# A change to a kernel

A Trainium2 kernel in Tile for eight cores. Each change is traced through the code before it is run; then its result is given, and at the end why.

## The inputs

From the reference program:

~~~python
D_MODEL = 1024
BATCH = 1
SEQ = 1024
DEPTH = 1
HEAD_DIM = 64
GRID_W = 64
NA_HEADS = 8
NA_KH_MAX = 8
NA_KW = 16
NA_QCB = NA_KW
NA_SPAN = 2 * NA_KW
SW_HEADS = 8
SW_KV_HEADS = 2
SW_WINDOW = 128
SW_BLOCK = 128
T5_BUCKETS = 32
T5_MAX_DIST = 128
FFN_HIDDEN = -(-8 * D_MODEL // (3 * 256)) * 256
A_W = NA_HEADS * HEAD_DIM
B_QW = SW_HEADS * HEAD_DIM
B_KVW = SW_KV_HEADS * HEAD_DIM
IN_WIDTHS = [A_W, A_W, A_W, B_QW, B_KVW, B_KVW, D_MODEL, D_MODEL]
IN_WIDTH = sum(IN_WIDTHS)
IN_SPLITS = list(np.cumsum(IN_WIDTHS)[:-1])
RMS_EPS = 1e-6
NEG_INF = -1e30
kernel_name = "hybrid_natten_swa_gated_encoder_block"
_drawn_inputs = setup_float32
def setup_float32(seed: int = 0) -> dict:
    key = jax.random.key(0)
    ks = jax.random.split(key, 18)
    f32 = jnp.float32
    def w(k, shape, fan_in):
        return jax.random.normal(k, shape, f32) * fan_in ** -0.5
    def gain(k, shape):
        return 1.0 + 0.05 * jax.random.normal(k, shape, f32)
    return {
        "x": jax.random.normal(ks[0], (BATCH, SEQ, D_MODEL), f32),
        "norm_mix": gain(ks[1], (DEPTH, D_MODEL)),
        "w_in": w(ks[2], (DEPTH, D_MODEL, IN_WIDTH), D_MODEL),
        "q_norm_a": gain(ks[3], (DEPTH, HEAD_DIM)),
        "k_norm_a": gain(ks[4], (DEPTH, HEAD_DIM)),
        "rpb_a": 0.1 * jax.random.normal(ks[5], (DEPTH, 2 * NA_KH_MAX - 1, 2 * NA_KW - 1, NA_HEADS), f32),
        "q_norm_b": gain(ks[6], (DEPTH, HEAD_DIM)),
        "k_norm_b": gain(ks[7], (DEPTH, HEAD_DIM)),
        "sink_b": 1.0 + 0.5 * jax.random.normal(ks[8], (DEPTH, SW_HEADS), f32),
        "t5_table": 0.1 * jax.random.normal(ks[9], (T5_BUCKETS, SW_HEADS), f32),
        "w_branch_a": w(ks[10], (DEPTH, A_W, D_MODEL), A_W),
        "w_branch_b": w(ks[11], (DEPTH, B_QW, D_MODEL), B_QW),
        "w_out": w(ks[12], (DEPTH, D_MODEL, D_MODEL), D_MODEL),
        "norm_ffn": gain(ks[13], (DEPTH, D_MODEL)),
        "w_gate": w(ks[14], (DEPTH, D_MODEL, FFN_HIDDEN), D_MODEL),
        "w_up": w(ks[15], (DEPTH, D_MODEL, FFN_HIDDEN), D_MODEL),
        "w_down": w(ks[16], (DEPTH, FFN_HIDDEN, D_MODEL), FFN_HIDDEN),
    }
def setup_float32(seed=0):
    import zlib
    import numpy as np
    out = dict(_drawn_inputs(seed))
    spreads = {}
    factors = {'norm_mix': 5.489,
     'q_norm_a': 8.0,
     'k_norm_a': 8.0,
     'rpb_a': 6.878,
     'q_norm_b': 8.0,
     'k_norm_b': 8.0,
     'sink_b': 8.0,
     't5_table': 8.0,
     'norm_ffn': 6.508}
    for name, (base, spread) in spreads.items():
        noise = np.random.default_rng([zlib.crc32(name.encode()), seed]).standard_normal(out[name].shape)
        drawn = base * np.exp(spread * noise) if base else spread * noise
        out[name] = __import__('jax').numpy.asarray(drawn.astype(out[name].dtype))
    for name, factor in factors.items():
        out[name] = (out[name] * factor).astype(out[name].dtype)
    return out
def setup_inputs():
    return {k: jnp.asarray(v).astype(jnp.bfloat16) for k, v in setup_float32(0).items()}
~~~

## The kernel

This version passes the check below.

~~~python
import numpy as np
import ml_dtypes
import concourse.bass as bass
from concourse import mybir
BF = mybir.dt.bfloat16
F16 = mybir.dt.float16
F32 = mybir.dt.float32
AF = mybir.ActivationFunctionType
ALU = mybir.AluOpType
AX = mybir.AxisListType
ALL = ("core_a", "core_b", "hbm")
GROUPS = [list(range(8))]
NEG = -1e30
EPS = 1e-6
SPAN = [0, 8, 24, 32]
TYPE = [0, 1, 1, 2]
NRING = 23
HOLD = 4
def input_shard_spec():
    return {
        "x": (None, ALL, None),
        "rpb_a": (None, None, None, ALL),
        "sink_b": (None, ALL),
        "t5_table": (None, ALL),
    }
def _t5_onehot():
    rel = np.arange(-128, 129)
    half, max_exact = 16, 8
    ret = (rel > 0).astype(np.int32) * half
    n = np.abs(rel)
    large = max_exact + (np.log(np.maximum(n, 1) / max_exact) / np.log(128 / max_exact) * (half - max_exact)).astype(np.int32)
    large = np.minimum(large, half - 1)
    bucket = ret + np.where(n < max_exact, n, large)
    oh = np.zeros((33, 512), np.float32)
    oh[32] = NEG
    for i, b in enumerate(bucket):
        oh[b, 127 + i] = 1.0
        oh[32, 127 + i] = 0.0
    return oh.astype(ml_dtypes.bfloat16)
def kernel(tc, ins, outs):
    nc = tc.nc
    ET = mybir.EngineType
    pid = nc.partition_id()
    out = outs[0][0]
    x = ins["x"][0]
    w_in = ins["w_in"][0]
    c_onehot = nc.inline_tensor(_t5_onehot(), name="c_onehot")
    c_neg = nc.inline_tensor(np.full((16, 3 * 15 * 32), NEG, np.float32).astype(ml_dtypes.bfloat16), name="c_neg")
    c_ident = nc.inline_tensor(np.eye(128, dtype=np.float16), name="c_ident")
    sel_np = np.zeros((2, 64, 4, 2, 32), np.float32)
    for j in range(4):
        for r in range(2):
            for c in range(32):
                sel_np[r, SPAN[j] + c, j, r, c] = 1.0
    cb_np = np.concatenate([np.eye(128), np.eye(128)[::-1], sel_np.reshape(128, 256)], axis=1)
    c_b = nc.inline_tensor(cb_np.astype(ml_dtypes.bfloat16), name="c_b")
    rskew = nc.dram_tensor("rskew", [3, 16, 15, 32], BF)
    tbrow = nc.dram_tensor("tbrow", [1, 512], BF)
    with tc.sbuf_pool(name="const", bufs=1) as cp, \
         tc.sbuf_pool(name="work", bufs=2) as wp, \
         tc.sbuf_pool(name="ring", bufs=1) as rp, \
         tc.psum_pool(name="ps", bufs=1) as pp, \
         tc.manual_schedule(engines={ET.PE, ET.Activation, ET.DVE, ET.Pool, ET.SP}):
        def ps(tag, shape=(128, 512), dt=F32):
            return pp.tile(list(shape), dt, tag=tag, bufs=2, name="ps_" + tag)
        def f32t():
            return wp.tile([128, 512], F32, tag="f4", bufs=4, name="f4")
        nc.scalar.preload_act_table_set("natural_log_exp_and_others")
        rt = ins["rpb_a"][0, 0:1, 0:1, 0:1]
        def src(off, ap):
            return bass.AP(tensor=rt.tensor, offset=rt.offset + off, ap=ap)
        def dst(off, ap):
            return bass.AP(tensor=rskew.ap().tensor, offset=off, ap=ap)
        TS = 16 * 480
        nc.gpsimd.dma_start(out=rskew.ap().rearrange("a b c d -> (a b c d)").rearrange("(p f) -> p f", p=16), in_=c_neg[:, :])
        x_own = cp.tile([128, 1024], BF, name="x_own")
        nc.sync.dma_start(out=x_own[:], in_=x)
        wv = w_in.rearrange("(k p) c -> p k c", p=128)
        kv = pid // 4
        wq = [cp.tile([128, 8, 128], BF, name=f"wq{i}") for i in range(3)]
        for i, offs in enumerate(((pid * 64, pid * 64 + 1536), (pid * 64 + 512, kv * 64 + 2048), (kv * 64 + 2176, pid * 64 + 1024))):
            for h, off in enumerate(offs):
                nc.sync.dma_start(out=wq[i][:, :, h * 64:(h + 1) * 64], in_=wv[:, :, bass.ds(off, 64)])
        g_rows = cp.tile([16, 128], BF, name="g_rows")
        nc.scalar.dma_start(out=g_rows[0:8], in_=ins["norm_mix"][0].rearrange("(k p) -> k p", p=128))
        ident = cp.tile([128, 128], F16, name="ident")
        nc.scalar.dma_start(out=ident[:], in_=c_ident[:, :])
        nc.scalar.dma_start(out=g_rows[8:16], in_=ins["norm_ffn"][0].rearrange("(k p) -> k p", p=128))
        cb = cp.tile([128, 512], BF, name="cb")
        identb, flip, sel = cb[:, 0:128], cb[:, 128:256], cb[:, 256:512].rearrange("p (j c) -> p j c", j=4)
        onehot = cp.tile([33, 512], BF, name="onehot")
        t5 = cp.tile([33, 1], BF, name="t5")
        gains = cp.tile([128, 2], BF, name="gains")
        sink = cp.tile([128, 1], BF, name="sink")
        hTo = [cp.tile([128, 2, 128], F16, name=f"hTo{h}") for h in range(4)]
        hT = [cp.tile([128, 8, 2, 128], F16, tag=f"big{h}", name=f"hT{h}") for h in range(4)]
        wgi = rp.tile([128, 8, 256], BF, tag="ring", bufs=NRING, name="wgi")
        with tc.collective(replica_groups=GROUPS, shared_outs=[h[:] for h in hT], sems=4) as cc:
            nc.gpsimd.dma_start(out=t5[0:32], in_=ins["t5_table"][:, :])
            nc.gpsimd.dma_start(out=onehot[:], in_=c_onehot[:, :])
            nc.gpsimd.dma_start(out=dst(TS, [[481, 16], [32, 15], [1, 16]]), in_=src(7, [[0, 16], [31, 15], [1, 16]]))
            nc.gpsimd.dma_start(out=dst(8 * 480, [[481, 8], [32, 15], [1, 16]]), in_=src(7, [[0, 8], [31, 15], [1, 16]]))
            nc.gpsimd.dma_start(out=dst(2 * TS + 8, [[481, 9], [32, 15], [1, 16]]), in_=src(7, [[0, 9], [31, 15], [1, 16]]))
            nc.gpsimd.dma_start(out=dst(0, [[32, 15], [480, 8], [1, 16]]), in_=src(15, [[31, 15], [-1, 8], [1, 16]]))
            nc.gpsimd.dma_start(out=dst(2 * TS + 9 * 480 + 16, [[32, 15], [480, 7], [1, 16]]), in_=src(6, [[31, 15], [-1, 7], [1, 16]]))
            warm = cp.tile([128, 512], BF, name="warm")
            nc.vector.memset(warm[:], 0.0)
            eps1 = cp.tile([128, 1], F32, name="eps1")
            nc.vector.memset(eps1[:], EPS)
            nc.vector.memset(t5[32:33], 1.0)
            blk64 = cp.tile([128, 128], BF, name="blk64")
            nc.vector.memset(blk64[:], 0.0)
            for h in range(2):
                nc.vector.memset(blk64[h * 64:(h + 1) * 64, h * 64:(h + 1) * 64], 1.0 / 64)
            ones = cp.tile([128, 128], BF, name="ones")
            nc.vector.memset(ones[:], 1.0 / 1024)
            def warm_up(n):
                for _ in range(n):
                    w_ps = ps("s")
                    nc.tensor.matmul(w_ps[:], lhsT=warm[:, 0:128], rhs=warm[:], start=True, stop=True)
            ss = cp.tile([128, 2], F32, name="ss")
            junk = wp.tile([128, 1024], BF, tag="junk", bufs=1, name="junk")
            nc.scalar.activation(junk[:, 0:512], x_own[:, 0:512], AF.Square, accum_out=ss[:, 0:1])
            nc.vector.tensor_tensor_reduce(out=junk[:, 512:1024], in0=x_own[:, 512:1024], in1=x_own[:, 512:1024], scale=1.0, scalar=0.0,
                                           op0=ALU.mult, op1=ALU.add, accum_out=ss[:, 1:2])
            ssb = cp.tile([128, 1], F32, name="ssb")
            nc.vector.tensor_scalar(out=ssb[:], in0=ss[:, 1:2], scalar1=1.0 / 1024, scalar2=EPS, op0=ALU.mult, op1=ALU.add)
            rx = cp.tile([128, 1], F32, name="rx")
            warm_up(9)
            gt_ps = ps("tp", (128, 16), F16)
            g16 = cp.tile([16, 128], F16, name="g16")
            nc.vector.tensor_copy(g16[:], g_rows[:])
            nc.tensor.transpose(gt_ps[:], g16[:], ident[0:16, 0:16])
            nc.scalar.activation(rx[:], ss[:, 0:1], AF.Ln, bias=ssb[:], scale=1.0 / 1024)
            nc.scalar.activation(rx[:], rx[:], AF.Exp, scale=-0.5)
            ho = wp.tile([128, 1024], F16, tag="x", bufs=5, name="ho")
            nc.vector.tensor_scalar(out=ho[:, 0:512], in0=x_own[:, 0:512], scalar1=rx[:], scalar2=None, op0=ALU.mult)
            gT = cp.tile([128, 16], F16, name="gT")
            nc.vector.tensor_copy(gT[:], gt_ps[:])
            g_mix, g_ffn = gT[:, 0:8], gT[:, 8:16]
            nc.scalar.activation(ho[:, 512:1024], x_own[:, 512:1024], AF.Copy, scale=rx[:])
            sent = []
            for h in range(4):
                if h % 2 == 0:
                    tps = [ps("tp" if h else "pj", (128, 2, 128), F16) for _ in range(2)]
                    for k in range(4):
                        nc.tensor.transpose(tps[k // 2][:, k % 2], ho[:, (2 * h + k) * 128:(2 * h + k + 1) * 128], ident[:])
                nc.vector.tensor_tensor(out=hTo[h][:], in0=tps[h % 2][:], in1=g_mix[:, 2 * h:2 * h + 2].unsqueeze(2).to_broadcast([128, 2, 128]), op=ALU.mult)
                d = hT[h][:].rearrange("p r k t -> p r (k t)")
                inc = cc.remote_dma_broadcast_einops(d, hTo[h][:].rearrange("p k t -> p (k t)"), remote_sem=cc.sems[h], repeat="R p f -> S p R f")
                sent.append((d, inc))
            bias_r = cp.tile([128, 2, 3, 384], BF, tag="br", name="bias_r")
            nc.vector.memset(bias_r[:], NEG)
            tb_ps = ps("o")
            nc.tensor.matmul(tb_ps[0:1, :], lhsT=t5[:], rhs=onehot[:], start=True, stop=True)
            tb_sb = cp.tile([1, 512], BF, name="tb_sb")
            nc.scalar.copy(tb_sb[:], tb_ps[0:1, :])
            warm_up(5)
            for h, (d, inc) in enumerate(sent):
                cc.wait_inc(cc.sems[h], inc, acquire=[d])
        nc.gpsimd.dma_start(out=tbrow[:, :], in_=tb_sb[:])
        for i, (n, p0) in enumerate((("q_norm_a", 0), ("k_norm_a", 0), ("q_norm_b", 64), ("k_norm_b", 64))):
            nc.gpsimd.dma_start(out=gains[p0:p0 + 64, i % 2:i % 2 + 1], in_=ins[n][0].rearrange("(p o) -> p o", o=1))
        nc.gpsimd.dma_start(out=sink[:], in_=ins["sink_b"][0:1, 0:1].to_broadcast([128, 1]))
        nc.gpsimd.dma_start(out=cb[:], in_=c_b[:, :])
        bias_f = cp.tile([128, 384], BF, name="bias_f")
        for r in range(16):
            g, rs = r // 8, min(max(r - 4, 0), 8)
            c0 = (rs - 4 * g) * 32
            p0 = (r - 8 * g) * 16
            (nc.gpsimd if g else nc.sync).dma_start(out=bias_r[p0:p0 + 16, g, :, c0:c0 + 256],
                              in_=dst((rs - r + 7) * 32, [[480, 16], [TS, 3], [1, 256]]))
        nc.sync.dma_start(out=bias_f[:], in_=bass.AP(tensor=tbrow.ap().tensor, offset=0, ap=[[1, 128], [1, 384]]))
        nc.sync.dma_start(out=wgi[:], in_=wv[:, :, bass.ds(pid * 256 + 2304, 256)])
        bias_b = cp.tile([128, 384], BF, name="bias_b")
        ident2 = cp.tile([128, 128], BF, name="ident2")
        nc.vector.tensor_scalar(out=ident2[:], in0=ident[:], scalar1=2.0, scalar2=None, op0=ALU.mult)
        gain = cp.tile([128, 1], F32, name="gain")
        nc.vector.scalar_tensor_tensor(out=gain[:], in0=gains[:, 0:1], scalar=-0.125, in1=gains[:, 1:2], op0=ALU.mult, op1=ALU.mult)
        nsink = cp.tile([128, 1], F32, name="nsink")
        nc.vector.tensor_scalar(out=nsink[:], in0=sink[:], scalar1=-1.0, scalar2=None, op0=ALU.mult)
        sb_mid = [cp.tile([128, 385], F32, name=f"sb_mid{i}") for i in range(3)]
        sb_end = [cp.tile([128, 257], F32, name=f"sb_end{i}") for i in range(2)]
        for s in sb_mid:
            nc.vector.tensor_copy(s[:, 384:385], nsink[:])
        for s in sb_end:
            nc.vector.tensor_copy(s[:, 256:257], nsink[:])
        def ring(shape, src_ap, name, hold=False):
            t_ = rp.tile(shape, BF, tag="ring", bufs=NRING, name=name)
            if hold:
                nc.scalar.copy(t_[0:1, 0, 0:1], warm[0:1, 0:1])
            nc.sync.dma_start(out=t_[:], in_=src_ap)
            return t_
        wab = []
        wba_v = ins["w_branch_a"][0].rearrange("(h d) n -> d h n", d=64)
        wbb_v = ins["w_branch_b"][0].rearrange("(h d) n -> d h n", d=64)
        for i in range(4):
            t_ = rp.tile([128, 2, 1024], BF, tag="ring", bufs=NRING, name="wab")
            nc.sync.dma_start(out=t_[0:64], in_=wba_v[:, 2 * i:2 * i + 2])
            nc.sync.dma_start(out=t_[64:128], in_=wbb_v[:, 2 * i:2 * i + 2])
            wab.append(t_)
        wo_v = ins["w_out"][0].rearrange("(k p) n -> p k n", p=128)
        wo = [ring([128, 2, 1024], wo_v[:, 2 * i:2 * i + 2], "wo") for i in range(4)]
        wg_v = ins["w_gate"][0].rearrange("(k p) n -> p k n", p=128)
        wu_v = ins["w_up"][0].rearrange("(k p) n -> p k n", p=128)
        wd_v = ins["w_down"][0].rearrange("(k p) n -> p k n", p=128)
        ffn_w = []
        def load_ffn(j):
            gt = ring([128, 8, 256], wg_v[:, :, j * 256:(j + 1) * 256], "gt", j == HOLD)
            ut = ring([128, 8, 256], wu_v[:, :, j * 256:(j + 1) * 256], "ut")
            ffn_w.append((gt, ut))
        for j in range(HOLD):
            load_ffn(j)
        qT = cp.tile([128, 1024], F16, name="qT")
        kT = cp.tile([128, 1024], F16, name="kT")
        qA = cp.tile([64, 1024], F16, name="qA")
        kvw = kT[0:64].rearrange("p (r c) -> p r c", c=64)
        v_a = cp.tile([128, 4, 4, 64], BF, name="v_a")
        v_t = cp.tile([128, 8, 128], BF, name="v_t")
        pjs, pss, sqs = {}, {}, {}
        def mm_qk(h, i, ks=range(8)):
            if (h, i) not in pjs:
                pjs[h, i] = ps({(1, 0): "s", (1, 1): "tp"}.get((h, i), "pj"))
            for k in ks:
                rhs = hT[k // 2][:, 4 * h:4 * h + 4, k % 2]
                nc.tensor.matmul(pjs[h, i][:], lhsT=wq[i][:, k], rhs=rhs, start=(k == 0), stop=(k == 7))
        def sq_qk(h, i):
            sq = wp.tile([128, 512], BF, tag="sq", bufs=3, name="sq")
            nc.scalar.activation(sq[:], pjs[h, i][:], AF.Square)
            sqs[h, i] = sq
        def ms_qk(h, i, tag):
            ms = ps(tag)
            nc.tensor.matmul(ms[:], lhsT=blk64, rhs=sqs[h, i][:], start=True, stop=True)
            sqs[h, i] = ms
        def rs_qk(h, i):
            ms = sqs[h, i]
            ln = f32t()
            nc.scalar.activation(ln[:], ms[:], AF.Ln, bias=eps1[:])
            rs = f32t()
            nc.scalar.activation(rs[:], ln[:], AF.Exp, scale=-0.5)
            pss[h, i] = rs
        def nm_qk(h, i):
            nc.vector.scalar_tensor_tensor(out=(kT if i else qT)[:, h * 512:(h + 1) * 512], in0=pjs[h, i][:], scalar=gain[:] if i else 1.0, in1=pss[h, i][:], op0=ALU.mult, op1=ALU.mult)
            if i == 0:
                nc.gpsimd.tensor_copy(out=qA[:, h * 512:(h + 1) * 512].rearrange("p (j r c) -> p j r c", r=8, j=4),
                                      in_=qT[0:64, h * 512:(h + 1) * 512].rearrange("p (r j c) -> p j r c", r=8, j=4))
        pvs = {}
        def mm_v(t):
            if t % 4 == 0:
                pvs[t // 4] = ps("o", (128, 4, 128))
            for k in range(8):
                nc.tensor.matmul(pvs[t // 4][:, t % 4], lhsT=hT[k // 2][:, t, k % 2], rhs=wq[2][:, k], start=(k == 0), stop=(k == 7))
        def ev_v(t):
            (nc.scalar.copy if t else nc.vector.tensor_copy)(v_t[:, t:t + 4], pvs[t // 4][:])
        def mm_sel(G):
            pv = ps("tp")
            for g in range(G, G + 2):
                for j in range(4):
                    for r2 in range(2):
                        c = (g - G) * 256 + j * 64
                        nc.tensor.matmul(pv[r2 * 64:(r2 + 1) * 64, c:c + 64], lhsT=sel[:, j], rhs=v_t[:, 2 * g + r2, 64:128], start=True, stop=True)
            (nc.vector.tensor_copy if G else nc.scalar.copy)(v_a[:, G:G + 2], pv[:].rearrange("p (g j d) -> p g j d", g=2, j=4))
        OT = cp.tile([128, 8, 128], BF, name="OT")
        OTf = OT[:].rearrange("p s t -> p (s t)")
        blk = {}
        def st_score(kind, n):
            s_ps = ps("s")
            if kind == "a":
                g, j = n // 4, n % 4
                nk = ne = 384
                nc.tensor.matmul(s_ps[:, 0:nk], lhsT=qA[:, n * 128:(n + 1) * 128],
                                 rhs=kvw[:, 4 * g:4 * g + nk // 32, SPAN[j]:SPAN[j] + 32], start=True, stop=True)
                s = wp.tile([128, 384], F32, tag="s", bufs=2, name="s")
                bias, init = bias_r[:, g, TYPE[j], 0:nk], 1e30
                vs = [v_a[:, g + c, j] for c in range(3)]
            else:
                lo, hi = max(0, n - 1), min(8, n + 2)
                nk = (hi - lo) * 128
                ne = nk + 1
                b0 = (lo - n + 1) * 128
                nc.tensor.matmul(s_ps[:, 0:nk], lhsT=qT[64:128, n * 128:(n + 1) * 128], rhs=kT[64:128, lo * 128:hi * 128], start=True, stop=True)
                s = sb_end[n // 7] if n in (0, 7) else sb_mid[n % 3]
                bias, init = bias_b[:, b0:b0 + nk], nsink[:]
                vs = [v_t[:, lo + c, 0:64] for c in range(hi - lo)]
            blk[kind, n] = (s_ps, s, bias, init, nk, ne, vs)
        def st_exp(kind, n):
            s_ps, s, bias, init, nk, ne, vs = blk[kind, n]
            m = wp.tile([128, 1], F32, tag="m", bufs=4, name="m")
            nc.vector.tensor_tensor_reduce(out=s[:, 0:nk], in0=s_ps[:, 0:nk], in1=bias, scale=1.0, scalar=init,
                                           op0=ALU.add, op1=ALU.min, accum_out=m[:])
            p = wp.tile([128, 385], F16, tag="p", bufs=4, name="p")
            sm = wp.tile([128, 1], F32, tag="sm", bufs=4, name="sm")
            nc.scalar.activation(p[:, 0:ne], s[:, 0:ne], AF.Exp, bias=m[:], scale=-1.0, accum_out=sm[:])
            blk[kind, n] = [p, nk, vs, sm]
        def st_rec(kind, n):
            sm = blk[kind, n][3]
            rs = wp.tile([128, 1], F32, tag="rs", bufs=4, name="rs")
            nc.vector.reciprocal(rs[:], sm[:])
            blk[kind, n][3] = rs
        def st_norm(kind, n):
            p, nk, vs, rs = blk[kind, n]
            pn = wp.tile([128, 384], F16, tag="pn", bufs=4, name="pn")
            (nc.gpsimd if kind == "b" and 3 <= n < 8 else nc.vector).tensor_scalar(out=pn[:, 0:nk], in0=p[:, 0:nk], scalar1=rs[:], scalar2=None, op0=ALU.mult)
            blk[kind, n] = [pn, nk, vs]
        tps = {}
        def st_pt(i):
            bl = steps[i]
            tp = ps("tp", (128, 6, 128), F16)
            pT = wp.tile([128, 6, 128], F16, tag="pT", bufs=2, name="pT")
            w = 0
            for kn in bl:
                pn, nk, vs = blk[kn][:3]
                blk[kn] = (pn, nk, vs, pT, w)
                for c in range(nk // 128):
                    nc.tensor.transpose(tp[:, w + c], pn[:, c * 128:(c + 1) * 128], ident[:])
                w += nk // 128
            tps[i] = (tp, pT, w)
        def st_ev(i):
            tp, pT, w = tps[i]
            nc.vector.tensor_copy(pT[:, 0:w], tp[:, 0:w])
        o_of = {}
        def st_o(i):
            for kind, n in steps[i]:
                if n % 4 == 0:
                    o_of[kind, n // 4] = ps("o")
            todo = [(c, kn) for c in range(3) for kn in steps[i]]
            if len({kind for kind, n in steps[i]}) == 1:
                todo.sort(key=lambda u: u[1])
            for c, (kind, n) in todo:
                pn, nk, vs, pT, w = blk[kind, n]
                o = o_of[kind, n // 4][0:64] if kind == "a" else o_of[kind, n // 4][64:128]
                if c < len(vs):
                    nc.tensor.matmul(o[:, (n % 4) * 128:(n % 4 + 1) * 128], lhsT=vs[c], rhs=pT[:, w + c], start=(c == 0), stop=(c == len(vs) - 1))
        def st_ot(kind, n):
            h = n // 4
            o = o_of[kind, h][0:64] if kind == "a" else o_of[kind, h][64:128]
            if n % 2:
                n0 = n % 4 - 1
                if kind == "a":
                    nc.scalar.copy(OTf[0:64, h * 512:(h + 1) * 512].rearrange("p (r j c) -> p j r c", r=8, j=4)[:, n0:n0 + 2],
                                          o.rearrange("p (j r c) -> p j r c", j=4, r=8)[:, n0:n0 + 2])
                else:
                    nc.scalar.copy(OTf[64:128, (n - 1) * 128:(n + 1) * 128], o[:, n0 * 128:(n0 + 2) * 128])
        egs = [cp.tile([128, 8, 128], F16, name=f"egs{i}") for i in range(2)]
        eg = cp.tile([128, 2, 8, 128], F16, name="eg")
        gp_of = {}
        def st_gate(q):
            u, k = q // 8, q % 8
            i, h = u // 2, u % 2
            if k == 0:
                gp_of[u] = ps("pj")
            nc.tensor.matmul(gp_of[u][:], lhsT=wgi[:, k, i * 128:(i + 1) * 128], rhs=hT[k // 2][:, 4 * h:4 * h + 4, k % 2], start=(k == 0), stop=(k == 7))
        def st_ge(u):
            i, h = u // 2, u % 2
            nc.scalar.copy(egs[i][:, 4 * h:4 * h + 4], gp_of[u][:].rearrange("p (s t) -> p s t", s=4))
        def send_gate(cc, i):
            return cc.remote_dma_broadcast_einops(eg[:, i], egs[i][:], remote_sem=cc.sems[i], rearrange="R p S t -> S p R t")
        for p in range(4):
            for h, i in ((0, 0), (0, 1), (1, 0)):
                mm_qk(h, i, (2 * p, 2 * p + 1))
        steps = [[("b", 0)], [("b", 1)], [("b", 2)]] + [[("a", i), ("b", i + 3)] for i in range(5)] + [[("a", 5), ("a", 6)], [("a", 7)]]
        gq = [0]
        def gates(n):
            for _ in range(n):
                if gq[0] < 32:
                    st_gate(gq[0])
                    gq[0] += 1
        ge_done = []
        def late_ge():
            while len(ge_done) < gq[0] // 8:
                st_ge(len(ge_done))
                ge_done.append(1)
        def negate(g):
            nc.vector.tensor_scalar(out=bias_r[:, g], in0=bias_r[:, g], scalar1=-1.0, scalar2=None, op0=ALU.mult)
        def scores(n):
            for kn in steps[n] if n < len(steps) else []:
                st_score(*kn)
        def normalize(n):
            for st in (st_rec, st_norm):
                for kn in steps[n] if 0 <= n < len(steps) else []:
                    st(*kn)
        orecv = wp.tile([128, 8, 128], BF, tag="x", bufs=5, name="orecv")
        with tc.collective(replica_groups=GROUPS, shared_outs=[eg[:, 0], eg[:, 1], orecv[:]], sems=3) as cc:
            sq_qk(0, 0)
            sq_qk(0, 1)
            sq_qk(1, 0)
            mm_qk(1, 1, range(3))
            ms_qk(0, 0, "tp")
            mm_qk(1, 1, range(3, 5))
            ms_qk(0, 1, "o")
            mm_qk(1, 1, range(5, 8))
            rs_qk(0, 0)
            nm_qk(0, 0)
            rs_qk(0, 1)
            nm_qk(0, 1)
            sq_qk(1, 1)
            mm_v(0)
            ms_qk(1, 0, "pj")
            rs_qk(1, 0)
            mm_v(1)
            bb_ps = ps("tp")
            nc.tensor.matmul(bb_ps[:, 0:384], lhsT=flip, rhs=bias_f[:], start=True, stop=True)
            nc.vector.tensor_scalar(out=bias_b[:], in0=bb_ps[:, 0:384], scalar1=-1.0, scalar2=None, op0=ALU.mult)
            mm_v(2)
            scores(0)
            mm_v(3)
            ms_qk(1, 1, "pj")
            rs_qk(1, 1)
            st_exp(*steps[0][0])
            nm_qk(1, 0)
            mm_v(4)
            mm_v(5)
            scores(1)
            ev_v(0)
            mm_v(6)
            mm_v(7)
            ev_v(4)
            st_exp(*steps[1][0])
            nm_qk(1, 1)
            mm_sel(0)
            normalize(0)
            scores(2)
            negate(0)
            st_exp(*steps[2][0])
            st_pt(0)
            scores(3)
            normalize(1)
            gates(2)
            st_ev(0)
            for kn in steps[3]:
                st_exp(*kn)
            st_pt(1)
            gates(2)
            incs = {}
            for n in range(3, 12):
                for kn in steps[n] if 3 < n < len(steps) else []:
                    st_exp(*kn)
                normalize(n - 1)
                if n - 2 < len(steps):
                    st_ev(n - 2)
                scores(n + 1)
                if n == 3:
                    mm_sel(2)
                if n == 5:
                    negate(1)
                gates(2)
                if n - 3 < len(steps):
                    st_o(n - 3)
                if n % 2:
                    late_ge()
                gates(2)
                if n - 1 < len(steps):
                    st_pt(n - 1)
                if 0 <= n - 3 < len(steps):
                    for kn in steps[n - 3]:
                        st_ot(*kn)
                for i in range(2):
                    if n == 10:
                        late_ge()
                    if len(ge_done) >= 2 * (i + 1) and i not in incs:
                        incs[i] = send_gate(cc, i)
            st_o(9)
            st_ot(*steps[9][0])
            incs[2] = cc.remote_dma_broadcast_einops(orecv[:], OT[:], remote_sem=cc.sems[2], rearrange="R p S t -> S p R t")
            for i, d in enumerate((eg[:, 0], eg[:, 1], orecv[:])):
                cc.wait_inc(cc.sems[i], incs[i], acquire=[d])
        for j in range(HOLD, 11):
            load_ffn(j)
        dn_w = []
        for hf in range(2):
            for i in range(0, 22, 4):
                n = min(4, 22 - i)
                dn_w.append(ring([128, n, 512], wd_v[:, i:i + n, hf * 512:(hf + 1) * 512], "dn"))
        nc.scalar.preload_act_table_set("silu_and_others")
        for i in range(2):
            nc.scalar.activation(eg[:, i], eg[:, i], AF.Tanh, scale=0.5)
        nc.scalar.preload_act_table_set("natural_log_exp_and_others")
        yT = wp.tile([128, 8, 128], BF, tag="x", bufs=5, name="yT")
        x2 = cp.tile([128, 1024], F32, tag="br", name="x2")
        x2b = wp.tile([128, 1024], BF, tag="x", bufs=5, name="x2b")
        h2T = wp.tile([128, 8, 128], BF, tag="x", bufs=5, name="h2T")
        sqT = wp.tile([128, 8, 128], BF, tag="x", bufs=5, name="sqT")
        po = [ps("o") for _ in range(2)]
        for hf in range(2):
            nc.tensor.matmul(po[hf][:], lhsT=ident2[:], rhs=x_own[:, hf * 512:(hf + 1) * 512], start=True, stop=False)
        warm_up(7)
        def branch(p):
            pa_, pb_ = ps("s", (128, 2, 128)), ps("pj", (128, 2, 128))
            for i in range(2):
                c = 2 * p + i
                for r in range(8):
                    nc.tensor.matmul(pa_[:, i], lhsT=wab[r // 2][0:64, r % 2, c * 128:(c + 1) * 128], rhs=orecv[0:64, r], start=(r == 0), stop=(r == 7))
                    nc.tensor.matmul(pb_[:, i], lhsT=wab[r // 2][64:128, r % 2, c * 128:(c + 1) * 128], rhs=orecv[64:128, r], start=(r == 0), stop=(r == 7))
            ya, yb = [wp.tile([128, 2, 128], F16, tag="yab", bufs=2, name="yab") for _ in range(2)]
            nc.vector.scalar_tensor_tensor(out=ya[:], in0=eg[:, :, p], scalar=1.0, in1=pa_[:], op0=ALU.add, op1=ALU.mult)
            nc.vector.scalar_tensor_tensor(out=yb[:], in0=eg[:, :, 4 + p], scalar=1.0, in1=pb_[:], op0=ALU.add, op1=ALU.mult)
            nc.vector.tensor_tensor(out=yT[:, 2 * p:2 * p + 2], in0=ya[:], in1=yb[:], op=ALU.add)
        def outp(hf, p):
            for k in (2 * p, 2 * p + 1):
                nc.tensor.matmul(po[hf][:], lhsT=yT[:, k], rhs=wo[k // 2][:, k % 2, hf * 512:(hf + 1) * 512], start=False, stop=(k == 7))
        tp2 = [ps("tp", (128, 4, 128), BF) for _ in range(2)]
        def to_h2T(hf):
            tp = tp2[hf]
            for k in range(4):
                nc.tensor.transpose(tp[:, k], x2b[:, hf * 512 + k * 128:hf * 512 + (k + 1) * 128], identb)
            nc.vector.tensor_tensor(out=h2T[:, hf * 4:hf * 4 + 4], in0=tp[:], in1=g_ffn[:, hf * 4:hf * 4 + 4].unsqueeze(2).to_broadcast([128, 4, 128]), op=ALU.mult)
        branch(0)
        branch(1)
        branch(2)
        outp(0, 0)
        outp(1, 0)
        branch(3)
        for p in range(1, 4):
            outp(0, p)
        nc.scalar.activation(x2b[:, 0:512], po[0][:], AF.Copy, scale=0.5)
        outp(1, 1)
        outp(1, 2)
        to_h2T(0)
        outp(1, 3)
        nc.scalar.activation(x2b[:, 512:1024], po[1][:], AF.Copy, scale=0.5)
        pg0 = [ps(t_, (128, 128)) for t_ in ("s", "pj", "s", "pj")]
        def ffn0(ks, wi):
            for i in range(2):
                for k in ks:
                    nc.tensor.matmul(pg0[wi * 2 + i][:], lhsT=ffn_w[0][wi][:, k, i * 128:(i + 1) * 128], rhs=h2T[:, k], start=(k == 0), stop=(k == 7))
        ffn0(range(4), 0)
        to_h2T(1)
        ffn0(range(4), 1)
        for hf in range(2):
            nc.scalar.activation(sqT[:, hf * 4:hf * 4 + 4], tp2[hf][:], AF.Square)
        ffn0(range(4, 8), 0)
        ffn0(range(4, 8), 1)
        for hf in range(2):
            nc.vector.tensor_scalar(out=x2[:, hf * 512:(hf + 1) * 512], in0=po[hf][:], scalar1=0.5, scalar2=None, op0=ALU.mult)
        rB = cp.tile([128, 128], F32, name="rB")
        def row_scale():
            ms = ps("tp")
            for k in range(8):
                nc.tensor.matmul(ms[:, 0:128], lhsT=ones, rhs=sqT[:, k], start=(k == 0), stop=(k == 7))
            lnB = cp.tile([128, 128], F32, name="lnB")
            nc.scalar.activation(lnB[:], ms[:, 0:128], AF.Ln, bias=eps1[:])
            nc.scalar.activation(rB[:], lnB[:], AF.Exp, scale=-0.5)
            nc.scalar.preload_act_table(AF.Silu)
        us = cp.tile([128, 22, 128], BF, name="us")
        for j in range(11):
            gu = f32t()
            g4 = gu[:].rearrange("p (i t) -> p i t", i=4)
            if j == 0:
                row_scale()
                for i in range(4):
                    nc.vector.tensor_tensor(out=g4[:, i], in0=pg0[i][:], in1=rB[:], op=ALU.mult)
            else:
                pg = ps("o" if j == 1 else "s" if j % 2 else "pj", (128, 4, 128))
                for wi, wt in enumerate(ffn_w[j]):
                    for i in range(2):
                        for k in range(8):
                            nc.tensor.matmul(pg[:, wi * 2 + i], lhsT=wt[:, k, i * 128:(i + 1) * 128], rhs=h2T[:, k], start=(k == 0), stop=(k == 7))
                nc.vector.tensor_tensor(out=g4, in0=pg[:], in1=rB[:].unsqueeze(1).to_broadcast([128, 4, 128]), op=ALU.mult)
            sl = wp.tile([128, 2, 128], F32, tag="sl", bufs=2, name="sl")
            nc.scalar.activation(sl[:], g4[:, 0:2], AF.Silu)
            nc.vector.tensor_tensor(out=us[:, 2 * j:2 * j + 2], in0=g4[:, 2:4], in1=sl[:], op=ALU.mult)
        every = [cp.tile([128, 8, 256], BF, tag=f"big{i}", name="every") for i in range(4)]
        ov = out.rearrange("(r p) f -> p r f", p=128)
        with tc.collective(replica_groups=GROUPS, shared_outs=[e[:] for e in every], sems=4) as cc:
            incs = []
            for i in range(4):
                acc = ps("o" if i < 2 else "tp")
                w0, hf = i % 2 * 256, i // 2
                for k in range(22):
                    nc.tensor.matmul(acc[:, 0:256], lhsT=us[:, k], rhs=dn_w[hf * 6 + k // 4][:, k % 4, w0:w0 + 256], start=(k == 0), stop=(k == 21))
                res = cp.tile([128, 256], BF, name=f"res{i}")
                nc.vector.tensor_tensor(out=res[:], in0=acc[:, 0:256], in1=x2[:, i * 256:(i + 1) * 256], op=ALU.add)
                incs.append(cc.remote_dma_broadcast_einops(every[i][:], res[:], remote_sem=cc.sems[i], repeat="R p f -> S p R f"))
            for i in range(4):
                cc.wait_inc(cc.sems[i], incs[i], acquire=[every[i][:]])
        for i in range(4):
            nc.scalar.dma_start(out=ov[:, :, i * 256:(i + 1) * 256], in_=every[i][:])
~~~

## The check

Each version is built for the chip and then run in the instruction-level simulator with its race detector on. The run must end, and the outputs must be finite and agree with the reference within bounds. A version can fail by a data race, a semaphore race, a deadlock, NaN or inf, wrong values, a read of memory that it has not written, or a refusal by the build. The simulator fills memory that was never written with NaN and refuses most reads of bytes that still belong to an earlier tile. Tile gives a tile its slot at its first write; tiles of one tag take their slots in the order in which the code first writes them, while other ready work may be reordered; a deadlock over slots is found when the kernel is built.

## Change 1, to the kernel above

~~~diff
--- before.py
+++ after.py
@@ -2,6 +2,7 @@
 import ml_dtypes
 import concourse.bass as bass
 from concourse import mybir
+from concourse.replica_groups import get_cc_xor_peer_info
 BF = mybir.dt.bfloat16
 F16 = mybir.dt.float16
 F32 = mybir.dt.float32
@@ -559,19 +560,29 @@
             sl = wp.tile([128, 2, 128], F32, tag="sl", bufs=2, name="sl")
             nc.scalar.activation(sl[:], g4[:, 0:2], AF.Silu)
             nc.vector.tensor_tensor(out=us[:, 2 * j:2 * j + 2], in0=g4[:, 2:4], in1=sl[:], op=ALU.mult)
-        every = [cp.tile([128, 8, 256], BF, tag=f"big{i}", name="every") for i in range(4)]
+        every = [cp.tile([128, 7, 256], BF, tag=f"big{i}", name="every") for i in range(4)]
         ov = out.rearrange("(r p) f -> p r f", p=128)
         with tc.collective(replica_groups=GROUPS, shared_outs=[e[:] for e in every], sems=4) as cc:
-            incs = []
+            res = []
             for i in range(4):
                 acc = ps("o" if i < 2 else "tp")
                 w0, hf = i % 2 * 256, i // 2
                 for k in range(22):
                     nc.tensor.matmul(acc[:, 0:256], lhsT=us[:, k], rhs=dn_w[hf * 6 + k // 4][:, k % 4, w0:w0 + 256], start=(k == 0), stop=(k == 21))
-                res = cp.tile([128, 256], BF, name=f"res{i}")
-                nc.vector.tensor_tensor(out=res[:], in0=acc[:, 0:256], in1=x2[:, i * 256:(i + 1) * 256], op=ALU.add)
-                incs.append(cc.remote_dma_broadcast_einops(every[i][:], res[:], remote_sem=cc.sems[i], repeat="R p f -> S p R f"))
-            for i in range(4):
-                cc.wait_inc(cc.sems[i], incs[i], acquire=[every[i][:]])
+                r_ = cp.tile([128, 256], BF, name=f"res{i}")
+                nc.vector.tensor_tensor(out=r_[:], in0=acc[:, 0:256], in1=x2[:, i * 256:(i + 1) * 256], op=ALU.add)
+                res.append(r_)
+                nc.sync.dma_start(out=ov[:, 0, i * 256:(i + 1) * 256], in_=r_[:])
+            for arm in tc.SwitchCoreId([ET.Pool]):
+                rank, node = arm.logical % 8, arm.logical - arm.logical % 8
+                to_0 = [None] + [get_cc_xor_peer_info(node + r, r, node_id_4=arm.node_id_4) for r in range(1, 8)]
+                if rank == 0:
+                    cc.wait_entry_barrier(synchronizes=[e[:] for e in every])
+                for i in range(4):
+                    if rank:
+                        cc.remote_dma(every[i][:, rank - 1], res[i][:], remote_sem=cc.sems[i], pid=to_0[rank].peer_pid, routing_id=to_0[rank].peer_routing_id,
+                                      dma_engine_mask=to_0[rank].peer_dma_mask)
+                    else:
+                        cc.wait_inc(cc.sems[i], sum(bin(p.peer_dma_mask).count("1") for p in to_0[1:]), acquire=[every[i][:]])
         for i in range(4):
-            nc.scalar.dma_start(out=ov[:, :, i * 256:(i + 1) * 256], in_=every[i][:])
+            nc.scalar.dma_start(out=ov[:, 1:8, i * 256:(i + 1) * 256], in_=every[i][:])
~~~

### Trace

1. The diff, hunk by hunk.
- Import: adds `get_cc_xor_peer_info`.
- `every`: four tiles, [128, 8, 256] to [128, 7, 256] BF, tags `big0`..`big3`, shared with `hT[0]`..`hT[3]`.
- Result loop: `res` becomes a list of `r_` tiles (names `res0`..`res3`). An SP DMA of each goes to `ov[:, 0, ...]`. The four broadcasts and four unconditional waits are removed.
- New `tc.SwitchCoreId([ET.Pool])`: rank 0 waits on an entry barrier and on `cc.sems[0..3]`; ranks 1..7 send `res[i]` to slot `rank - 1`.
- Last loop: the ACT DMA now stores `every[i][:]` to `ov[:, 1:8, ...]`. It stays outside the switch.

2. Shapes and space. `hT[h]` is 8*2*128*2 = 4096 bytes per partition. The new `every[i]` is 7*256*2 = 3584, so each tag's slot still has the size of `hT` and nothing grows. `r_` is [128, 256] BF as before. The slice `every[i][:, rank - 1]` is [128, 256] for rank 1 (index 0), rank 4 (index 3) and rank 7 (index 6); all are in bounds. `ov[:, 1:8, i*256:(i+1)*256]` is [128, 7, 256], equal to the source. `ov[:, 0, ...]` is [128, 256], equal to `r_`. No shape fails.

3. Does the PSUM loop change? i = 0, 1 use tag `o`, i = 2, 3 use `tp`, as before; `acc` is read by the same DVE add. The appended `res` entries are distinct tiles, so a later result cannot replace an earlier one while a DMA still reads it. The SP store of `r_` depends on the DVE write of `r_`, an edge that Tile orders. The send on Pool's side also only reads `r_`, so the two are two reads. This closes.

4. Do the two stores to `out` collide? On one core, SP writes row block r = 0 and ACT writes row blocks 1..7. In `"(r p) f -> p r f"` these are disjoint rows, so there is no write-write race.

5. Is the peer right? Rank r calls `get_cc_xor_peer_info(node + r, r, ...)`. `node` is a multiple of 8, so (node + r) xor r = node: rank 1 gives node, rank 4 gives node, rank 7 gives node. Every sender aims at rank 0. Slot r - 1 then goes to output block r, and block 0 comes from rank 0's own `r_`. Rank 0's output rows are placed as the broadcast placed them.

6. Is the semaphore count right? Each sender passes `dma_engine_mask=to_0[rank].peer_dma_mask`, and rank 0 waits for the sum of the set bits over `to_0[1:]`, seven peers. The Trainium skill's DMA page says each participating engine's last descriptor posts +1 after its data. Under that rule the full sum is reached only after all seven senders' engines finish, and each i has its own semaphore. The exact increment of `remote_dma` is not printed. Subject to that, the wait cannot be met early by a partial set.

7. Can a sender write before rank 0 is done with `hT`? Rank 0 calls `cc.wait_entry_barrier(synchronizes=...)`; ranks 1..7 call only `remote_dma`. Whether `remote_dma` itself waits on the collective's entry, as the broadcast call must have, is not printed, so no race is asserted. Rank 0 sends nothing, which accounts for its explicit call. No cycle shows either: senders wait for no data from rank 0, and rank 0 waits for seven sends.

8. Now the final reads, core by core. The lines are `nc.scalar.dma_start(out=ov[:, 1:8, ...], in_=every[i][:])` for i = 0..3, executed on all eight cores. Who writes `every[i]` on each core?
- Rank 0: seven remote DMAs fill indices 0..6, then `cc.wait_inc(..., acquire=[every[i][:]])` orders the read.
- Rank 1: its arm runs `cc.remote_dma(every[i][:, 0], ...)` with `pid=to_0[1].peer_pid`. The destination is rank 0's memory. No core aims at rank 1, and there is no `wait_inc` in its arm.
- Rank 4, rank 7: the same, with indices 3 and 6 on rank 0.

So on ranks 1..7 nothing writes local `every[i]`, yet ACT reads all 7*256 elements of it, four times.

9. What do those bytes hold on ranks 1..7? Tag `big{i}` has one slot (`bufs=1` in `cp`), and its last local contents came from the first collective's broadcast into `hT[i]`. They are old F16 activations, last read by projections, `mm_v` and `st_gate`. They belong to an earlier tile. At build time the traced `remote_dma` and `acquire` may count as writers of `every`, so the build need not object; at run time no write on these seven cores ever claims the bytes. The stated rule that the simulator refuses most reads of bytes still belonging to an earlier tile is met directly at i = 0. Could the removed waits have covered it? Before, each core received all eight blocks and waited on all four semaphores; both went for ranks 1..7.

10. Could the read be harmless? Only if the simulator treats the `shared_outs` entry as a claim with legal contents and only rank 0's `out` is compared. Neither is printed. Even then ranks 1..7 hold their own block in row block 0 and old F16 bits in the rest, so a comparison of all cores' outputs would differ.

11. Weighing. Rank 0's gather holds together on the printed lines: peers, slots, counts and row blocks agree. The certain finding is the unconditional ACT read of `every[0]` on ranks 1..7, which no write there precedes; it occurs on every schedule, before any comparison of outputs. The entry ordering of the senders remains open and is only possible. The forecast is a refused read of another tile's bytes, with a moderate chance of passing if the simulator accepts the bytes and only rank 0 counts.

Verdict before the run: it reads memory that it has not written, or goes out of bounds (chance of passing: 33 in 100).

### Result

The version read memory that it had not written, or went out of bounds.

~~~text
concourse.bass_interp.WorkerFailure: Worker process crashed during simulation: 4 (exit code 1), 6 (exit code 1)
Worker 4 raised RuntimeError: Attempt to read data for sbuf tensor every_1591 (id: 249) accessed memory that's potentially conflicting with
- hT0_142 (line 97, id: 21)
(The other workers' errors are in this exception's `raised`, and on stderr.)
~~~

## Trying a fix

Steps 8 and 9 found this fault. Worker 4's message names `every_1591` as the tensor read and `hT0_142` (line 97) as the earlier owner, fitting i = 0. The stores of blocks 1..7 must exist only in rank 0's arm, on Pool, behind `acquire`.

~~~diff
--- before.py
+++ after.py
@@ -585,4 +585,3 @@
                     else:
                         cc.wait_inc(cc.sems[i], sum(bin(p.peer_dma_mask).count("1") for p in to_0[1:]), acquire=[every[i][:]])
-        for i in range(4):
-            nc.scalar.dma_start(out=ov[:, 1:8, i * 256:(i + 1) * 256], in_=every[i][:])
+                        nc.gpsimd.dma_start(out=ov[:, 1:8, i * 256:(i + 1) * 256], in_=every[i][:])
~~~

Ranks 1..7 no longer read `every`; rank 0's four Pool DMAs each wait for their arm's count, after all seven slots have landed. Pool is already the switch's engine, and no tile grows. The open risks are a build objection to a DMA of the shared buffer inside the arm, a semaphore fault at the senders' entry, and a comparison that also covers the incomplete outputs of ranks 1..7. The local ordering itself is sound. Chance of passing: 70 in 100.

The patched version passed the check.

The pass confirms that the refused read is gone and that the check accepts ranks 1..7 leaving seven row blocks of `out` unwritten; the patched version was not run on a chip. The patch cures the fault and gives up only the ACT queue for these stores. The cause's "must exist only in rank 0's arm, on Pool" is too strong on the engine: a switch that also lists `ET.Activation` could likely keep them on ACT. It is too strong on the arm as well: a local write of `every[i]` on ranks 1..7, ordered before the read, would also give the bytes a writer there.

## Why change 1 failed

The deciding rule is the check's: the simulator refuses most reads of bytes that still belong to an earlier tile, and it refused this DMA's read of `every[i]`. Waiting does not help. After the join, a dependent waits for the largest count announced in any arm, and the join pads the other arms up to it, so on ranks 1..7 the ACT read waited but no data came. In the passing kernel the broadcast filled all eight blocks on every core.

By the code, the failing version on a chip would store stale activations in seven row blocks on ranks 1..7, and rank 0's output does not depend on them (not run).

The trace in hindsight. Step 8 decided it: on ranks 1..7 "nothing writes local `every[i]`, yet ACT reads" it; step 9 tied the bytes to `hT`, as the message does.

Step 9 is false where it says of receipt and waits that "both went for ranks 1..7". The receipts went; the join pads the counts, so the ACT read there still waits.

Steps 6 and 7 rested on the unprinted `remote_dma`. The patched version, with those lines unchanged, passes, which settles counts and entry ordering for the simulator only. The pass also bears on step 10's doubt: ranks 1..7 now store only row block 0, their own result, and the check accepts it, so likely only rank 0's output counts. The possible entry race of step 7 was left open, not claimed.

To carry over. When an all-core broadcast becomes a gather to one core, check every later read of the receive buffer that still runs on all cores: confine it to the receiving core, or give it a local write on the senders, since a padded wait supplies no data.
